# A change to a kernel

A Trainium2 kernel in Tile. Each change is traced through the code before it is run; then its result is given, and at the end why.

## The inputs

From the reference program:

~~~python
D_MODEL = 1024
BATCH = 1
SEQ = 1024
DEPTH = 2
N_MIXERS = 2
N_A = (DEPTH + 1) // 2
N_B = DEPTH // 2
N_META = 16
EXPAND = 2
E_CONV = EXPAND * D_MODEL
CONV_WIDTH = 3
E_MLSTM = EXPAND * D_MODEL
N_HEADS = 4
DV = E_MLSTM // N_HEADS
DK = DV // 2
QK = N_HEADS * DK
CHUNK = 64
RMS_EPS = 1e-6
kernel_name = "hybrid_shortconv_mlstm_interleaved"
_drawn_inputs = setup_inputs
def setup_inputs(seed: int = 0) -> dict:
    key = jax.random.key(seed)
    ks = jax.random.split(key, 12)
    f32 = jnp.float32
    x = jax.random.normal(ks[0], (BATCH, SEQ, D_MODEL), f32)
    meta_tokens = jax.random.normal(ks[1], (N_META, D_MODEL), f32)
    norm_w = 1.0 + 0.05 * jax.random.normal(ks[2], (DEPTH, D_MODEL), f32)
    conv_in_w = jax.random.normal(ks[3], (N_A, D_MODEL, 4 * E_CONV), f32) * D_MODEL ** -0.5
    conv_w = jax.random.normal(ks[4], (N_A, CONV_WIDTH, E_CONV), f32) * CONV_WIDTH ** -0.5
    conv_out_w = jax.random.normal(ks[5], (N_A, E_CONV, D_MODEL), f32) * E_CONV ** -0.5
    n_in = 2 * QK + 3 * E_MLSTM + 2 * N_HEADS
    mlstm_in_w = jax.random.normal(ks[6], (N_B, D_MODEL, n_in), f32) * D_MODEL ** -0.5
    i_bias = 0.1 * jax.random.normal(ks[7], (N_B, N_HEADS), f32)
    f_bias = jnp.linspace(3.0, 6.0, N_HEADS, dtype=f32)[None, :] + 0.1 * jax.random.normal(ks[8], (N_B, N_HEADS), f32)
    mlstm_gate_b = jnp.concatenate([i_bias, f_bias], axis=-1)
    mlstm_head_norm_w = 1.0 + 0.05 * jax.random.normal(ks[9], (N_B, E_MLSTM), f32)
    mlstm_out_w = jax.random.normal(ks[10], (N_B, E_MLSTM, D_MODEL), f32) * E_MLSTM ** -0.5
    final_norm_w = 1.0 + 0.05 * jax.random.normal(ks[11], (D_MODEL,), f32)
    return {"x": x, "meta_tokens": meta_tokens, "norm_w": norm_w, "conv_in_w": conv_in_w,
            "conv_w": conv_w, "conv_out_w": conv_out_w, "mlstm_in_w": mlstm_in_w,
            "mlstm_gate_b": mlstm_gate_b, "mlstm_head_norm_w": mlstm_head_norm_w,
            "mlstm_out_w": mlstm_out_w, "final_norm_w": final_norm_w}
def setup_inputs(seed=0):
    import zlib
    import numpy as np
    out = dict(_drawn_inputs(seed))
    spreads = {}
    factors = {'mlstm_head_norm_w': 4.128}
    for name, (base, spread) in spreads.items():
        noise = np.random.default_rng([zlib.crc32(name.encode()), seed]).standard_normal(out[name].shape)
        drawn = base * np.exp(spread * noise) if base else spread * noise
        out[name] = __import__('jax').numpy.asarray(drawn.astype(out[name].dtype))
    for name, factor in factors.items():
        out[name] = (out[name] * factor).astype(out[name].dtype)
    return out
~~~

## The kernel

This version passes the check below. Parts that the changes do not touch are left out, as marked.

~~~python
from contextlib import ExitStack
from copy import copy
from functools import partial
import concourse.bass as bass
import concourse.tile as tile
from concourse import bass_isa, mybir
from concourse._compat import with_exitstack
F32 = mybir.dt.float32
F16 = mybir.dt.float16
I32 = mybir.dt.int32
AF = mybir.ActivationFunctionType
ALU = mybir.AluOpType
# ... lines 13 to 15 left out
P = 128
D = 1024
KT = D // P
# ... lines 19 to 21 left out
TH = TOK // 2
# ... lines 23 to 29 left out
HALF = 512
# ... lines 31 to 42 left out
def trunk(ctx, tc, hx, wci, wco, wqk, wv, woz, wg, wmo, cw, nw, gb, hnw, fnw, out):
    nc = tc.nc
    const = ctx.enter_context(tc.tile_pool(name="const", bufs=1))
    small = ctx.enter_context(tc.tile_pool(name="small", bufs=4))
    wraw = ctx.enter_context(tc.tile_pool(name="wraw", bufs=3))
    wsum = ctx.enter_context(tc.tile_pool(name="wsum", bufs=2))
    whl = ctx.enter_context(tc.tile_pool(name="whl", bufs=5))
    big = ctx.enter_context(tc.tile_pool(name="big", bufs=1))
# ... lines 51 to 62 left out
    def block_scale(mx, t, name):
        e = exponent(mx, name)
        s = small.tile([P, 1], F32, tag="s", name=f"s_{name}", bufs=8)
        inv = small.tile([P, 1], F32, tag="inv", name=f"inv_{name}", bufs=8)
# ... lines 67 to 69 left out
    def times(a, b, name, tag="ds"):
        t = small.tile([P, 1], F32, tag=tag, name=name, bufs=8)
# ... lines 72 to 75 left out
    def split(dst, raw, s, eng=None, only=("hi", "lo")):
        hi, lo = dst
# ... lines 78 to 87 left out
    class Unit:
        def __init__(self, src, name, a21=False, layer=None, plain=False):
            self.src, self.name, self.a21, self.layer, self.plain, self.left = src, name, a21, layer, plain, 5
            self.ops, self.r, self.mx, self.rooms, self.sums, self.raws = {}, None, None, {}, [], None
        def put(self, raw, names, tag, only=("hi", "lo")):
            n = raw.shape[1]
            if tag not in self.rooms:
                self.rooms[tag] = tuple(whl.tile([P, 2, 512], F16, tag=x, name=f"{x}{tag}_{self.name}") for x in ("whi", "wlo"))
            t = self.rooms[tag]
            split(pair(t, slice(None), slice(0, n)), raw, self.s, only=only)
            for i, x in enumerate(names):
                self.ops[x] = pair(t, slice(None), i)
        def load(self, which=(0, 1)):
            self.r = self.r or [None, None]
            for i in which:
                r = self.raws[i] if self.raws else wraw.tile([P, 2, 512], F32, tag="raw", name=f"r{i}_{self.name}")
                nc.sync.dma_start(r, self.src[:, 2 * i : 2 * i + 2])
                self.r[i] = r
        def largest(self, which=(0, 1)):
# ... lines 107 to 110 left out
        def largest_in(self, *quarters):
            if self.mx is None:
                self.mx = small.tile([P, 4], F32, tag="mx4", name=f"mx_{self.name}", bufs=1)
            for i in quarters:
                absmax(self.mx[:, i : i + 1], self.r[i // 2][:, i % 2, :])
        def scales(self):
# ... lines 117 to 122 left out
                self.sums.append(wsum.tile([P, 2, 512], F32, tag="sum", name=f"s{i}_{self.name}"))
# ... lines 124 to 127 left out
        def operands(self, step, *only):
            only = only or ("hi", "lo")
            if step == "a":
                self.put(self.r[0], ("P1", "P2"), step, only)
            elif step == "b":
                self.put(self.sums[0], ("P6", "P5"), step, only)
            elif step == "c":
                self.put(self.sums[1], ("P7", "P3"), step, only)
            elif self.a21:
                self.put(self.r[1], ("A21", "P4"), step, only)
            else:
                self.put(self.r[1][:, 1:2, :], ("P4",), step, only)
        def stages(self):
            if self.plain:
                for stage in (self.load, self.largest, self.scales):
                    stage()
                    yield
                self.put(self.r[0], ("P1", "P2"), "a")
                yield
                self.put(self.r[1], ("A21", "P4"), "d")
                yield
                return
            if self.r is None:
                self.load()
            if self.mx is None:
                self.largest()
            self.scales()
# ... lines 155 to 157 left out
            for step in "abcd":
                self.operands(step)
                yield
    class GateUnit:
        def __init__(self, src, name):
            self.src, self.name, self.left = src, name, 2
        def stages(self):
            raw = wraw.tile([P, 2, 512], F32, tag="raw", name=f"raw_{self.name}")[:, 0, :]
# ... lines 166 to 170 left out
            self.w = whl.tile([P, 2, 512], F16, tag="whi", name=f"whl_{self.name}").rearrange("p a (k c) -> p (a k) c", c=128)
# ... lines 172 to 197 left out
    class Operands:
        def __init__(self, groups, spare=None, s=None, t1=0):
            self.first = t1
# ... lines 201 to 205 left out
        def hi(self, x, i, gs=None):
            for g in gs or range(len(self.q)):
                o, q = self.dst[g][x][0], self.q[g][i]
                if self.s is None:
                    nc.scalar.copy(o, q)
                else:
                    nc.scalar.activation(o, q, AF.Identity, scale=self.s)
        def lo(self, x, i, gs=None, eng=None):
# ... lines 214 to 227 left out
        def t1(self, eng=None, gs=None):
            self.sub(self.first, 1, 0, eng, gs)
        def t2(self, eng=None):
            self.sub(4, 3, self.first, eng)
        def t3(self, eng=None):
            self.sub(1, 3, 1, eng)
        def t4(self, eng=None):
            self.sub(2, 2, 4, eng)
    def moving_ops(groups, s, eng=None):
        u = Operands(groups, None, s)
        u.put("P1", 0)
        u.put("P2", 2)
        u.t1()
        u.put("P3", 3)
        u.t3(eng)
        u.t2()
        u.put("P6", 4)
        u.put("P5", 0)
        u.put("P7", 1)
        u.t4(eng)
        u.put("P4", 2)
# ... lines 249 to 297 left out
    with tc.tile_pool(name="rise", bufs=1, space=PSUM) as p:
# ... lines 299 to 301 left out
    ident16 = const.tile([P, P], F16, name="ident16")
# ... lines 303 to 322 left out
        def __init__(self, tmp, acc, n, blocks, name, sums=None):
# ... lines 324 to 356 left out
    class Normed:
        def __init__(self, pool, i, cols, name, spare=None):
            self.i, self.cols = i, cols
            n = cols[0].stop - cols[0].start
            self.rooms = tiles = [pool.tile([P, 2, 2, 2, n], F32, name=f"u32_{name}_{r}") for r in range(2)]
# ... lines 362 to 368 left out
        def gain(self, x, gs=(0, 1)):
            for q, hv, w in self.tiles(x, gs):
                nc.scalar.activation(q, hv, AF.Identity, scale=w)
        def scale(self, x, rs, gs=(0, 1), eng=None):
# ... lines 373 to 377 left out
    class Squares:
# ... lines 379 to 383 left out
        def square(self):
            nh, hv = self.quarters.pop(0)
            if self.sums[nh] is not None:
                sq = self.pool.tile([P, 2, self.w], F32, tag="sq", name=f"sq_{self.name}", bufs=3)
                self.squares.append((nh, sq))
            else:
                self.sums[nh] = sq = self.room[:, nh]
                self.terms[nh].append(sq)
            nc.scalar.activation(sq, hv, AF.Square)
        def add(self, eng):
            nh, sq = self.squares.pop(0)
            o = self.sums[nh]
            eng.tensor_tensor(out=o, in0=o, in1=sq, op=ALU.add)
        def total(self, rstd, nh):
            blocks = rstd.blocks // 2
            terms = self.terms[nh] + [sq for n, sq in self.squares if n == nh]
            self.terms[nh], self.squares = [], [x for x in self.squares if x[0] != nh]
            return [partial(rstd.add, t[:, m, b * rstd.n : (b + 1) * rstd.n], (nh * blocks + b,), False) for t in terms for m in range(2) for b in range(blocks)]
    def pool(stack, name, **kw):
        return stack.enter_context(tc.tile_pool(name=name, reuse_waits="tile", **{"bufs": 1, **kw}))
# ... lines 404 to 413 left out
    with ExitStack() as l0:
        psum = pool(ps0, "ps0", bufs=4, space=PSUM)
        cpp = pool(l0, "cp0", bufs=4, side="right")
# ... lines 417 to 422 left out
            return psum.tile([P, 2, 512], F32, tag="acc", name=name)
# ... lines 424 to 429 left out
        uo0 = [[tuple(p.tile([P, 2, TH], F16, name=f"u0_{r}_{x}_{i}") for x in ("hi", "lo")) for i in range(len(OPS))] for r, p in enumerate((kept_pool, ub_b))]
# ... lines 431 to 441 left out
        with ExitStack() as n0:
            nt = pool(n0, "nt0")
            b12 = tuple(nt.tile([P, 4, TH], F16, name=f"b12_{x}") for x in ("hi", "lo"))
            u32 = Normed(nt, 0, cols, "a")
            u = Operands(
                [
                    (q, {"B12": pair(b12, slice(None), slice(2 * r, 2 * r + 2)), **dict(zip(OPS, uo0[r]))})
                    for r, q in enumerate(u32.quarters)
                ],
                u32.spare,
            )
            rstds = [Rstd(nt, flat(acc_tile(f"psn{nh}")), TH // 5, 5, f"a{nh}") for nh in range(2)]
            held = [u32.quarters[kt % 2][kt // 4 * 2 + 1][:, kt // 2 % 2] for kt in range(KT)]
# ... lines 455 to 459 left out
            def total(nh, kts):
                for kt in kts:
                    rstds[nh].add(held[kt], range(5), kt == KT - 1)
            def product(name, *terms):
                acc = acc_tile(f"{name}_xc0")
                for n, (a, b) in enumerate(terms):
                    feed(
                        spans(acc), lambda kt: pair(unit.ops[a], slice(None), slice(kt * P, (kt + 1) * P)),
# ... lines 468 to 470 left out
            with by_hand(mybir.EngineType.PE):
# ... lines 472 to 481 left out
                rstds[0].root()
# ... lines 483 to 485 left out
                rs0 = rstds[0].back()
                u32.scale(0, rs0, (0,))
# ... lines 488 to 492 left out
                u32.gain(2, (1,))
                squares(1, (6, 7))
                u32.scale(0, rs0, (1,))
                plus(6, 7)
                u32.scale(2, rs0, (1,), nc.gpsimd)
                total(1, (5, 7))
                step()
                u.hi("P1", 0)
                rstds[1].root()
                u.lo("P1", 0)
                u.hi("P2", 2, (1,))
                rs1 = rstds[1].back()
            with by_hand():
                u.lo("P2", 2, (1,), nc.gpsimd)
                u32.scale(2, rs0, (0,))
                u.hi("P2", 2, (0,))
                u.lo("P2", 2, (0,))
# ... lines 510 to 512 left out
                c11 = product("c11", ("P1", "P1"), ("P2", "P2"))
                c21 = product("c21", ("A21", "P1"), ("P4", "P2"))
                u32.gain(3)
                u32.scale(3, rs1, eng=nc.gpsimd)
                u32.scale(1, rs1)
                u.hi("B12", 1)
                u.lo("B12", 1)
                u.hi("P3", 3)
                u.lo("P3", 3)
                c22 = product("c22", ("A21", "B12"), ("P4", "P3"))
                c12 = product("c12", ("P1", "B12"), ("P2", "P3"))
# ... lines 524 to 530 left out
                u.hi("P6", 4)
                u.lo("P6", 4)
                step()
                u.hi("P5", 0)
                u.lo("P5", 0)
# ... lines 536 to 538 left out
                u.t4(nc.gpsimd)
                u.hi("P7", 1)
                u.lo("P7", 1)
                step()
                step()
                u.hi("P4", 2)
                u.lo("P4", 2)
        tmp = pool(t0, "tmp0")
        gt = tuple(tmp.tile([P, 7, 2, TH], F16, name=f"g_{x}") for x in ("hi", "lo"))
        def project(name, on11, on12, on21, on22):
            unit = take(name)
            ops = unit.ops
# ... lines 551 to 553 left out
            def run(x, acc, fresh):
                i = OPS.index(x)
                feed(spans(acc), lambda kt: pair(ops[x], slice(None), slice(kt * P, (kt + 1) * P)), lambda kt, c: pair(uo0[kt // 2][i], slice(None), kt % 2, c), 4, fresh)
            x = acc_tile(f"x_{name}")
            w = acc_tile(f"w_{name}")
            run("P1", x, True)
            p1 = copy_out(x, ds, "p1", name)
            run("P2", w, True)
            on11(w, ds, p1)
            step()
            run("P6", x, False)
            u2 = copy_out(x, ds, "u2", name)
            run("P5", w, True)
            p5 = copy_out(w, ds, "p5", name)
            step()
            run("P7", x, False)
# ... lines 570 to 572 left out
            run("P3", w, False)
            on12(w, ds, u2)
            step()
            run("P4", x, False)
# ... lines 577 to 579 left out
        def conv_tile(j, g, between):
# ... lines 581 to 594 left out
            if j == NJ - 1:
                for un in range(2):
                    units[f"co3_{un}"].largest()
# ... lines 598 to 617 left out
        class Lane:
            def __init__(self, ops, new, pieces, quarter):
                self.ops, self.new, self.pieces, self.quarter = ops, new, pieces, quarter
        def add_product(name, groups, inv_g, copies, hook=None, direct_in=None, order=None):
            by_products = isinstance(inv_g, dict)
            taken = {}
            for un, gi in order or [(un, gi) for un in range(2) for gi in range(len(groups))]:
                lanes = groups[gi]
                if un not in taken:
                    unit = units.pop(f"{name}_{un}") if by_products else take(f"{name}_{un}")
                    taken[un] = unit.ops, None if by_products else times(unit.inv, inv_g, f"ds_{name}_{un}")
# ... lines 629 to 631 left out
                ops, ds = taken[un]
                if by_products:
                    ds = inv_g[un, gi]
                def run(op, lanes, accs, fresh):
                    for lane, acc in zip(lanes, accs):
                        for pieces in lane.pieces(acc):
                            for n in range(6):
                                (q, kt), passes = ((n // 2, n % 2), ((0, 0), (1, 0), (0, 1))) if by_products else ((n % 3, n // 3), PASSES)
                                a, b = passes[q]
                                for o, m, cols, opens in pieces:
                                    mm(
                                        o, ops[op][a][:, kt * 256 + m * P : kt * 256 + (m + 1) * P], lane.ops[op][b][:, kt, cols],
                                        fresh and opens and n == 0, n == 5,
                                    )
                                    fill()
# ... lines 647 to 659 left out
                def done(i, *quarters):
                    if hook:
                        hook(un, gi, i, [(nh, lane.quarter(un, mh, nh)) for mh, nh in quarters for lane in lanes])
                    elif i in ("P2", "P5", "P3"):
                        step()
                x, w = tiles("x"), tiles("w")
                run("P1", lanes, x, True)
                via_copy(lanes, x, 0, 0, "p1")
                done("P1")
                run("P2", lanes, w, True)
                direct(lanes, w, 0, 0)
                done("P2", (0, 0))
                run("P6", lanes, x, False)
                via_copy(lanes, x, 0, 1, "u2")
                done("P6")
                if len(lanes) == 1 and not order:
                    w = tiles("v")
                run("P5", lanes, w, True)
                direct(lanes, w, 1, 1)
                done("P5")
                run("P7", lanes, x, False)
                via_copy(lanes, x, 1, 1, "u3")
                done("P7", (1, 1))
                run("P3", lanes, w, False)
                direct(lanes, w, 0, 1)
                done("P3", (0, 1))
                run("P4", lanes, x, False)
                direct(lanes, x, 1, 0)
                done("P4", (1, 0))
        def whole_lane(ops, m):
            return Lane(
                ops, lambda name: used(acc_tile(name)),
# ... lines 692 to 694 left out
        def part_lane(ops, split):
            n = split[0].stop - split[0].start
            return Lane(
                ops, lambda name: acc_tile(name)[:, :, :n],
# ... lines 699 to 711 left out
        def group_ops(G, g32, mxg):
            s, inv = block_scale(mxg, WT, f"g{G}")
            if G == 3:
                flat = g32.rearrange("p e a n -> p e (a n)")
                for cs, ops in zip(SPLIT0, part_ops):
                    moving_ops([([flat[:, 2 * kh : 2 * kh + 2, c] for kh in range(2) for c in cs], ops)], s, nc.gpsimd)
# ... lines 718 to 725 left out
        for j in range(NJ):
            jj = j % 4
            if jj == 0:
                g_new = tmp.tile([P, 4, 2, TH], F32, tag="g32", name=f"g32_{j}")
                m_new = small.tile([P, 4], F32, tag="mxg", name=f"mxg_{j}", bufs=2)
            if j == NJ - 1:
                early = pool(ahead, "ahead", side="right")
                for un in range(2):
                    unit = units[f"co3_{un}"]
                    unit.raws = [early.tile([P, 2, 512], F32, name=f"early_{un}_{i}") for i in range(2)]
                    unit.load()
# ... lines 737 to 751 left out
        uo = tuple(ub.tile([P, 7, 4, HALF], F16, name=f"u1_{x}") for x in ("hi", "lo"))
        um = ub.tile([P, KT, 48], F16, name="um")
# ... lines 754 to 757 left out
        free = [t for ops in uo0[0] for t in ops]
        def kept_tile(dtype=F16, n=TOK):
# ... lines 760 to 777 left out
        def plain(ops, mh, kt, sl=slice(0, P)):
            x = (("P1", "P2"), ("A21", "P4"))[mh][kt // 4]
            o = (kt % 4) * P
            return pair(ops[x], slice(None), slice(o + sl.start, o + sl.stop))
        def meta_products(ops, pm, opened=False):
            for mh in range(2):
                for kt in range(KT):
                    w = plain(ops, mh, kt)
                    first, last = mh == 0 and kt == 0, mh == 1 and kt == KT - 1
                    mm(pm[:, mh * 48 : (mh + 1) * 48], w[0], um[:, kt, :], first and not opened, False)
                    mm(pm[:, mh * 48 : mh * 48 + NMETA], w[1], um[:, kt, 0:NMETA], False, last)
        def meta_keys(pm, name):
            pm = pm.rearrange("p (m n) -> p m n", m=2)
            k32 = small.tile([P, 2, NMETA], F32, tag="k32", name=name, bufs=2)
# ... lines 792 to 795 left out
        dram = l1.enter_context(tc.tile_pool(name="dram1", bufs=1, space=DRAM))
# ... lines 797 to 811 left out
        units["co3_1"].rooms = {"a": room("P7"), "b": room("P4"), "c": room("P3"), "d": room("P6")}
        ds3 = {}
        for un in range(2):
# ... lines 815 to 817 left out
            else:
                unit.scales()
                for i in range(4):
                    unit.sum(i)
                unit.operands("a")
                unit.operands("d")
# ... lines 824 to 829 left out
        nt = pool(l0, "nt1", side="right")
        sqs = [Squares(nt, 264 - 8 * part, f"b{part}") for part in range(2)]
        u32 = Normed(nt, 1, halves, "b", [x.room.rearrange("p a b n -> p (a b n)")[:, : 2 * HALF].rearrange("p (a n) -> p a n", a=2) for x in sqs])
        u = Operands(
            [(q, {x: pair(uo, slice(None), i, slice(2 * r, 2 * r + 2)) for i, x in enumerate(OPS)}) for r, q in enumerate(u32.quarters)],
            u32.spare,
        )
        m32 = nt.tile([P, KT, NMETA], F32, name="m32")
        k_unit, q_unit, v_unit = units.pop("k0"), units.pop("q0"), units["v0_0"]
        k_unit.load()
        q_unit.load((0,))
        pool_, vector = nc.gpsimd, nc.vector
        rstds, rs, at = [None, None], [None, None], [None, None]
        def square(part):
            sqs[part].square()
        def add(part, eng):
            sqs[part].add(eng)
        def totals(part, nh, then=None, behind=0):
            if rstds[part] is None:
                rstds[part] = Rstd(nt, flat(acc_tile(f"psm{part}")), (88, 128)[part], (6, 4)[part], f"b{part}")
            fillers.extend([lambda: None] * behind)
            for nh in (nh,) if then is None else (nh, then):
                fillers.extend(sqs[part].total(rstds[part], nh))
        def rooted(part):
            while fillers:
                fill()
            rstds[part].root()
        def spread(part):
            at[part] = rstds[part].spread()
        def copied(part):
            rs[part] = nt.tile([P, at[part].shape[1]], F32, name=f"rs_b{part}")
# ... lines 861 to 863 left out
        def scale(x, part, gs, eng=None):
            u32.scale(x, tokens(rs[part] if eng else at[part], part), gs, eng)
        def meta_columns():
            nc.gpsimd.tensor_tensor(out=m32, in0=h[:, :, meta], in1=rs[0][:, None, meta].broadcast_to([P, KT, NMETA]), op=ALU.mult)
            nc.gpsimd.tensor_tensor(out=m32, in0=m32, in1=nws[1][:, :, None].broadcast_to([P, KT, NMETA]), op=ALU.mult)
            split((um[:, :, 0:NMETA], um[:, :, 32 : 32 + NMETA]), m32, None)
        def table(func=AF.Sqrt):
            nc.scalar.activation(root, eps, func)
        k_sum, q_sum = k_unit.sum, q_unit.sum
        first, second, both = (0,), (1,), (0, 1)
        co3 = units["co3_1"].operands
        plan = {
            (0, 0, "P2"): [(square, 0), (k_unit.largest, (0,))],
            (0, 0, "P6"): [(table,)],
            (0, 0, "P5"): [(k_unit.largest, (1,))],
            (0, 0, "P7"): [(co3, "b", "hi")],
            (0, 0, "P3"): [(square, 0), (square, 0)],
            (0, 0, "P4"): [(k_unit.scales,), (square, 0), (co3, "b", "lo")],
            (1, 0, "P1"): [(add, 0, pool_), (co3, "c", "hi")],
            (1, 0, "P2"): [(square, 0), (co3, "c", "lo")],
            (1, 0, "P5"): [(add, 0, pool_)],
            (1, 0, "P7"): [(add, 0, vector)],
# ... lines 886 to 904 stand in the diff
            for act, *given in plan.get((un, part, name), ()):
                act(*given)
        with by_hand(mybir.EngineType.PE):
            add_product(
                "co3", [[part_lane(o, c)] for o, c in zip(part_ops, SPLIT0)], ds3, copy_two, hook,
                lambda un, part, tag: un == part == 1 and tag == "u3", [(un, part) for part in range(2) for un in range(2)],
            )
            acc = {x: acc_tile(f"{x}0") for x in "qk"}
            pg = acc_tile("pg")
            def gate_terms(o, terms, first, last):
                w = g_unit.w
                for i, (kt, hi, lo) in enumerate(terms):
                    mm(o, w[:, kt, :], hi, first and i == 0, False)
                    fill()
                    mm(o[:64], w[:, kt, 0:64], lo, False, last and i == len(terms) - 1)
                    fill()
            def gates_of(c, x, k0, first=False, last=False):
                gate_terms(pg[:, c], [(k0 + k, *pair(u_ops[x], slice(None), k)) for k in range(4)], first, last)
            unit_of = {"k": k_unit, "q": q_unit}
            def run(which, x, i, fresh=False):
                ops = unit_of[which].ops[x]
                feed(
                    [(acc[which][:, i], slice(None))], lambda kt: pair(ops, slice(None), slice(kt * P, (kt + 1) * P)),
                    lambda kt, c: pair(u_ops[x], slice(None), kt, c), 4, fresh,
                )
            def copy_acc(which, i, t):
                nc.scalar.activation(t, acc[which][:, i], AF.Identity, scale=qkv)
            def axpy(which, i, t):
                nc.vector.scalar_tensor_tensor(out=t, in0=acc[which][:, i], scalar=qkv, in1=t, op0=ALU.mult, op1=ALU.add)
            more = rs[0][:, :HALF]
            of = {("k", 0, 0): w_tiles[0], ("q", 0, 0): w_tiles[1], ("k", 1, 1): w_tiles[2], ("q", 1, 1): more, ("k", 0, 1): w_tiles[0], ("q", 0, 1): w_tiles[1]}
            def kept(which, mh, nh):
                v = of[which, mh, nh]
                keep(kept_at(which, mh, nh), v)
                if which == "q":
                    for c, run in ((1, slice(CHUNK, HALF)),) if nh == 0 else ((2, slice(0, CHUNK)), (3, slice(CHUNK, HALF))):
                        nc.scalar.copy(qd[c][:, mh], v[:, run])
# ... lines 942 to 964 stand in the diff
            copy_acc("q", 0, of["q", 0, 0])
            u.hi("P5", 0)
            run("k", "P2", 1, True)
            axpy("k", 1, of["k", 0, 0])
            u.t3(pool_)
            u.t2()
            run("q", "P2", 1, True)
            u.hi("P3", 3)
# ... lines 973 to 981 stand in the diff
            run("k", "P5", 1, True)
            copy_acc("k", 1, of["k", 1, 1])
            run("q", "P5", 1, True)
# ... lines 985 to 992 stand in the diff
            k_unit.rooms["d"] = [t[:, :1024].rearrange("p (a n) -> p a n", a=2) for t in sq_rooms[:2]]
            q_unit.rooms["d"] = [sq_rooms[2][:, i * 512 : (i + 1) * 512].rearrange("p (a n) -> p a n", a=1) for i in range(2)]
# ... lines 995 to 1001 stand in the diff
            gate, real = sqs[0].room.rearrange("p a b n -> p (a b n)")[: 32 + NH, :TOK], slice(NMETA, TOK)
            m, e_row, logf, b, i_row = (rows[i][:NH] for i in (0, 1, 3, 4, 5))
            ga = rows[3][32 : 32 + NH]
            zero, ne = rs[1][:NH, : CHUNK + NMETA], left[0][:NH, :NC]
            for cols, src in ((real, pg.rearrange("p c n -> p (c n)")), (meta, pgm)):
                nc.scalar.activation(gate[:, cols], src[: 32 + NH], AF.Identity, scale=dsg[: 32 + NH], bias=gb_sb[: 32 + NH])
                nc.vector.scalar_tensor_tensor(out=gate[:, cols], in0=src[64 : 96 + NH], scalar=dsg[: 32 + NH], in1=gate[:, cols], op0=ALU.mult, op1=ALU.add)
            logi, gf = gate[:NH], gate[32 : 32 + NH]
            u.hi("P4", 2)
# ... lines 1011 to 1018 stand in the diff
            nc.vector.memset(zero, 0.0)
            v_unit.scales()
            v_unit.sum(0)
            v_unit.sum(1)
            run("k", "P6", 0)
            copy_acc("k", 0, of["k", 0, 1])
            nc.scalar.activation(ga, ga, AF.Ln, bias=1.0)
            table(AF.Exp)
            axpy("k", 1, of["k", 0, 1])
            nc.vector.scalar_tensor_tensor(out=logf, in0=gf, scalar=0.0, in1=ga, op0=ALU.min, op1=ALU.subtract)
# ... lines 1029 to 1034 stand in the diff
            for s in seg:
                nc.vector.tensor_tensor_scan(out=b[:, s], data0=logf[:, s], data1=zero[:, : s.stop - s.start], initial=0.0, op0=ALU.add, op1=ALU.add)
            kept("k", 0, 1)
            v_unit.operands("a", "hi")
            run("k", "P7", 0)
            axpy("k", 0, of["k", 1, 1])
            nc.vector.tensor_tensor(out=e_row, in0=m, in1=b, op=ALU.subtract)
            nc.sync.dma_start(e_d, e_row)
            a_row, w_row = logi, gate[32 : 32 + NH]
            for c, s in enumerate(seg[: NC - 1]):
                nc.vector.tensor_scalar(out=ne[:, c : c + 1], in0=e_row[:, s.stop - 1 : s.stop], scalar1=-1.0, scalar2=None, op0=ALU.mult)
            nc.vector.tensor_tensor(out=a_row, in0=logi, in1=b, op=ALU.subtract)
            for s in seg[1:]:
                nc.scalar.activation(i_row[:, s], e_row[:, s], AF.Exp, scale=-1.0, bias=m[:, s.start - 1 : s.start])
            nc.sync.dma_start(i_d[:, seg[1].start :], i_row[:, seg[1].start :])
            dec = decays(0, left[1])
            run("q", "P7", 0)
            for c, s in enumerate(seg[: NC - 1]):
                nc.scalar.activation(w_row[:, s], a_row[:, s], AF.Exp, bias=ne[:, c : c + 1])
            axpy("q", 0, of["q", 1, 1])
            v_unit.operands("a", "lo")
            run("k", "P4", 0)
# ... lines 1057 to 1061 left out
            run("q", "P4", 0)
# ... lines 1063 to 1075 left out
            meta_keys(km, "k32_0")
            v_unit.sum(2)
            v_unit.sum(3)
            for step_ in "bcd":
                v_unit.operands(step_)
        ps0.close()
        psum = pool(l1, "ps1", bufs=4, space=PSUM)
    one = pool(l1, "one1")
    def acc_tile(name):
        return psum.tile([P, 512], F32, tag="acc", name=name)
# ... lines 1086 to 1088 left out
    def w_tile(name):
        return tmp.tile([P, HALF], F32, tag="w", name=name, bufs=4)
    def project(name, sc, on11, on12, on21, on22, fresh_tile=w_tile, tokens_out=False, extra=None, during=None):
        unit = take(name)
        ops, s = unit.ops, unit.s
# ... lines 1094 to 1096 left out
        def run(x, acc, fresh):
            if not tokens_out:
                feed([(acc, slice(None))], lambda kt: pair(ops[x], slice(None), slice(kt * P, (kt + 1) * P)), lambda kt, c: pair(u_ops[x], slice(None), kt, c), 4, fresh)
                return
            for kt in range(4):
                for q, (a, b) in enumerate(PASSES):
                    for t in range(4):
                        mm(
                            acc[:, t * P : (t + 1) * P], u_ops[x][b][:, kt, t * P : (t + 1) * P], ops[x][a][:, kt * P : (kt + 1) * P],
                            fresh and kt == 0 and q == 0 and t == 0, kt == 3 and q == 2,
                        )
# ... lines 1108 to 1116 left out
        run("P1", x, True)
        p1 = copy_out(x, "p1")
        run("P2", w, True)
# ... lines 1120 to 1123 left out
        run("P6", x, False)
        u2 = copy_out(x, "u2")
        run("P5", w, True)
        p5 = copy_out(w, "p5")
        step()
        run("P7", x, False)
# ... lines 1130 to 1132 left out
        run("P3", w, False)
        on12(axpy(w, u2))
        step()
        run("P4", x, False)
        on21(x, ds)
        if extra:
            extra(ops)
# ... lines 1140 to 1142 left out
    v_m, kw_m, p_m = (spots[0].bitcast(F16)[:NR, i : i + n] for i, n in ((0, DV), (DV, 256), (DV + 256, CHUNK)))
    one_m = one.tile([NR, 1], F16, name="one_m")
# ... lines 1145 to 1148 left out
    ones16 = one.tile([P, 1], F16, name="ones16")
    nc.vector.memset(ones16, 1.0)
    def q_or_k(hd, which, ip=None):
# ... lines 1152 to 1166 left out
        def meta_k(ops):
            pm = s_tile(f"km{hd}")[:, :96]
            meta_products(ops, pm)
# ... lines 1170 to 1179 left out
    def score_units(hd, s_q, s_k):
        mx = small.tile([P, 2, 2], F32, tag="mxqk", name=f"mxqk{hd}", bufs=1)
# ... lines 1182 to 1184 left out
        mp = small.tile([P, 2, 2], F32, tag="mp", name=f"mp{hd}", bufs=1)
        nc.gpsimd.partition_all_reduce(mp.rearrange("p a b -> p (a b)"), mx.rearrange("p a b -> p (a b)"), channels=P, reduce_op=bass_isa.ReduceOp.max)
        mq = small.tile([P, 2], F32, tag="mq", name=f"mq{hd}", bufs=1)
        nc.vector.tensor_tensor(out=mq, in0=mp[:, :, 0], in1=mp[:, :, 1], op=ALU.max)
        nc.vector.tensor_scalar(out=mq, in0=mq, scalar1=2.0 ** -40, scalar2=None, op0=ALU.max)
        e = small.tile([P, 2], I32, tag="eqk", name=f"eqk{hd}", bufs=1)
        nc.vector.tensor_scalar(out=e, in0=mq.bitcast(I32), scalar1=0x7F800000, scalar2=None, op0=ALU.bitwise_and)
        c = small.tile([P, 3], F32, tag="cqs", name=f"cqs{hd}", bufs=2)
# ... lines 1193 to 1196 left out
        kq = small.tile([P, 1], F32, tag="kq", name=f"kq{hd}", bufs=2)
# ... lines 1198 to 1203 left out
        hi, lo = t[0:NMETA, cols], t[64 : 64 + NMETA, cols]
# ... lines 1205 to 1211 left out
    def values(hd, at, during):
        v = tuple(at.tile([P, 8, DV], F16, name=f"v{x}_{hd}") for x in ("hi", "lo"))
        kv = small.tile([P, 2], F32, tag="kv", name=f"kv{hd}", bufs=2)
        for un in range(2):
# ... lines 1216 to 1219 left out
            def meta_v(ops):
                pm = s_tile(f"vm{hd}_{un}")[:48, : 2 * P]
                for mh in range(2):
                    for kt in range(KT):
                        w = plain(ops, mh, kt)
                        o = slice(mh * P, (mh + 1) * P)
                        first, last = mh == 0 and kt == 0, mh == 1 and kt == KT - 1
                        mm(pm[:, o], um[:, kt, :], w[0], first, False)
# ... lines 1228 to 1247 left out
        km = small.tile([P, 1], F32, tag="km", name=f"km{hd}", bufs=2)
        nc.vector.tensor_tensor(out=km, in0=kv[:, 0:1], in1=kv[:, 1:2], op=ALU.min)
        fix = small.tile([P, 2], F32, tag="fix", name=f"fix{hd}", bufs=2)
        nc.vector.reciprocal(fix, kv)
        nc.vector.tensor_scalar(out=fix, in0=fix, scalar1=km, scalar2=None, op0=ALU.mult)
        return v, km, fix
    class Attention:
# ... lines 1255 to 1261 left out
        def weighted_keys(self):
# ... lines 1263 to 1267 left out
            for c in range(NC - 1):
                ps = s_tile(f"kw{hd}_{c}")
                room = n32[0][:, 0] if c == 0 else n32[1][:, 1 + c]
                t = tuple(room.bitcast(F16).rearrange("p (x b n) -> p x b n", x=2, b=2)[:, x] for x in range(2))
# ... lines 1272 to 1281 left out
        def decayed_queries(self, c):
            t = tuple(self.at.tile([P, 2, CHUNK], F16, tag=f"qd{x}", name=f"qd{x}{self.hd}_{c}", bufs=2) for x in ("hi", "lo"))
            split(t, qd[c], self.c_q)
            self.qdc[c] = t
        def weights(self, c):
# ... lines 1287 to 1306 left out
            p = tuple(at.tile([P, CHUNK + P], F16, tag=f"p{x}", name=f"p{x}{hd}_{c}", bufs=3) for x in ("hi", "lo"))
# ... lines 1308 to 1319 left out
        def state(self, v, c):
# ... lines 1321 to 1338 left out
            t = tuple(at.tile([P, 2, DV], F16, tag=f"st{x}", name=f"st{x}{hd}_{c}", bufs=2) for x in ("hi", "lo"))
# ... lines 1340 to 1353 left out
            nk = at.tile([P, 2], F32, tag="nk", name=f"nk{hd}_{c}", bufs=2)
# ... lines 1355 to 1381 left out
        def run(self, v, km, fix):
            self.state(v, 0)
            self.own(v, 0)
            self.weights(2)
            self.numerators(0, fix)
            self.state(v, 1)
            self.decayed_queries(2)
            self.own(v, 1)
            self.earlier(1)
            self.numerators(1, fix)
            self.weights(3)
            self.state(v, 2)
            self.decayed_queries(3)
            self.own(v, 2)
            self.earlier(2)
            self.numerators(2, fix)
            self.norms(0, km)
            self.own(v, 3)
            self.earlier(3)
            self.numerators(3, fix)
        def norms(self, half, km):
# ... lines 1403 to 1407 left out
            for vt in range(4):
                sq = ssv if vt == 0 else w_tile(f"sqn{hd}_{half}_{vt}")
                nc.scalar.activation(sq, n[:, vt, :], AF.Square)
                if vt > 0:
                    nc.gpsimd.tensor_tensor(out=ssv, in0=ssv, in1=sq, op=ALU.add)
# ... lines 1413 to 1420 left out
            nc.scalar.activation(den, den, AF.Square, scale=km)
# ... lines 1422 to 1442 left out
        def run(self, which, un, during=None):
            name = f"{'oz'[which]}{self.hd}_{un}"
            fn = AF.Silu if which else AF.Sigmoid
            def done(mh, nh):
                def f(t):
                    nc.scalar.activation(t, t, fn)
                    self.apply(which, un, mh, nh, t)
                return f
            def done_acc(acc, ds):
                t = self.zt(f"f_{name}")
                nc.scalar.activation(t, acc, fn, scale=ds)
                self.apply(which, un, 1, 0, t)
            project(name, lambda unit: unit.ds, done(0, 0), done(0, 1), done_acc, done(1, 1), fresh_tile=self.zt, during=during)
    qk = score_units(0, q_unit.s, k_unit.s)
# ... lines 1457 to 1460 left out
        nc.scalar.activation(t, acc, AF.Identity, scale=ds)
        return t
    def whole_lane(ops, m):
        return Lane(
            ops, acc_tile, lambda acc: [[(acc, m, slice(None), True)]],
            lambda un, mh, nh: h[:, mh * 4 + un * 2 + m, halves[nh]],
        )
    def part_lane(ops, split):
        return Lane(
            ops, lambda name: acc_tile(name).rearrange("p (a n) -> p a n", a=2),
# ... lines 1471 to 1473 left out
    def last_products(gates, zp, gp):
# ... lines 1475 to 1483 left out
        ops, ds = unit.ops, unit.ds
        units[f"mo{hd}_0"].rooms = {"b": room("P1", 0), "c": room("P1", 1), "d": room("P5", 0)}
        step()
        def run(x, acc, fresh):
            feed([(acc, slice(None))], lambda kt: pair(ops[x], slice(None), slice(kt * P, (kt + 1) * P)), lambda kt, c: pair(u_ops[x], slice(None), kt, c), 4, fresh)
# ... lines 1489 to 1496 left out
        gt1 = gp.tile([P, 2, 7, 2, n], F16, name="mg_last")
        gt0 = uo[1][:, 2:6].rearrange("p a b c -> p (a b c)")[:, : 2 * 7 * 2 * n].rearrange("p (x o k c) -> p x o k c", x=2, o=7, k=2)
        gs = {}
        for part, g, (spare, first) in ((1, gt1, rooms32("P6", 0)), (0, gt0, rooms32("P3", 0))):
            ops_g = {x: tuple(g[:, y, i] for y in range(2)) for i, x in enumerate(OPS)}
            gs[part] = Operands([([n32[part][:, 2 * kh : 2 * kh + 2, i * n : (i + 1) * n] for kh in range(2) for i in range(2)], ops_g)], [spare], t1=5)
            gs[part].q[0].append(first)
        places = [qd[c] for c in range(1, NC)] + rooms32("P7", 0)
        sums = {}
        squares = [r for x in ("P2", "P4") for r in rooms32(x, 0)]
# ... lines 1507 to 1509 left out
        rstds = {p: Rstd(fq, s_tile(f"rf{p}"), 128, 4, f"f{p}", psf[:, 16 * p :]) for p in parts}
        adds = {0: [], 1: []}
        def square(part, quarter, by_ones=False):
# ... lines 1513 to 1516 left out
            sq = sums[part, nh] if fresh else squares.pop(0)
            nc.scalar.activation(sq, hv, AF.Square)
            if by_ones:
                late.append((nh, sq))
            elif not fresh:
                adds[part].append((sums[part, nh], sq))
        def add(part, eng):
            to, sq = adds[part].pop(0)
            eng.tensor_tensor(out=to, in0=to, in1=sq, op=ALU.add)
            squares.append(sq)
        def total(part, nh, term=None):
            term = sums[part, nh] if term is None else term
            for m in range(2):
                rstds[part].add(term[:, m], range(2 * nh, 2 * nh + 2), m == 1)
# ... lines 1531 to 1534 left out
        def gain(part, kt, nh=None):
            for k in (kt, kt + 1):
                o = place(k, slice(part * HALF, (part + 1) * HALF) if nh is None else quarter(part, nh))[:, 0]
                nc.scalar.activation(o, o, AF.Identity, scale=fnw_sb[:, k : k + 1])
# ... lines 1539 to 1546 left out
        with by_hand(mybir.EngineType.PE):
            following = units[f"mo{hd}_1"]
            following.load()
            x, w = acc_tile("x_z_last"), acc_tile("w_z_last")
            run("P1", x, True)
            p1 = copy_out(x, "p1")
            run("P5", w, True)
# ... lines 1554 to 1556 left out
            run("P6", x, False)
# ... lines 1558 to 1560 left out
            run("P3", w, False)
# ... lines 1562 to 1564 left out
            run("P7", x, False)
# ... lines 1566 to 1568 left out
            run("P2", v, True)
# ... lines 1570 to 1574 left out
            run("P4", x, False)
# ... lines 1576 to 1579 left out
            gs[1].put("P1", 0)
            gs[1].put("P2", 2)
            ds_of = {(0, 0): times(units[f"mo{hd}_0"].inv, inv1, "ds_last_00")}
            gs[1].put("P6", 4)
# ... lines 1584 to 1586 left out
            def put(part, name):
                gs[part].put(name, {"P1": 0, "P2": 2, "P6": 4, "P5": 5, "P7": 1, "P3": 3, "P4": 2}[name])
# ... lines 1589 to 1600 left out
            def squares_of(part, n):
                for _ in range(n):
                    square(part, todo[part].pop(0))
            def finish1():
                for nh in range(2):
                    total(1, nh, sums[1, nh])
                rstds[1].root()
            cols1 = slice(HALF, 2 * HALF)
            def back1():
                rs_part1.append(rstds[1].back(spots[1][:, :HALF]))
# ... lines 1611 to 1618 left out
            pool_, vector = nc.gpsimd, nc.vector
            plan = {
                (0, 0, "P1"): [(put, 1, "P5"), (gate,), (gs[1].t4, pool_), (gates.magnitude, 2, 0)],
                (0, 0, "P2"): [(put, 1, "P7")],
                (0, 0, "P6"): [(put, 1, "P3")],
                (0, 0, "P5"): [(gates.magnitude, 3, 0), (put, 1, "P4"), (scale0,)],
                (0, 0, "P7"): [(put, 0, "P1"), (gs[0].t2, pool_), (put, 0, "P2"), (gs[0].t3, pool_)],
                (0, 0, "P3"): [(put, 0, "P6"), (gs[0].t4, pool_)],
                (0, 0, "P4"): [(put, 0, "P5")],
                (0, 1, "P1"): [(put, 0, "P7")],
                (0, 1, "P2"): [(put, 0, "P3")],
                (0, 1, "P6"): [(following.largest_in, 3)],
                (0, 1, "P5"): [(scales_1,), (put, 0, "P4")],
                (0, 1, "P7"): [(step,)],
                (0, 1, "P3"): [(step,)],
                (0, 1, "P4"): [],
                (1, 0, "P1"): [(step,)],
                (1, 0, "P2"): [(step,), (squares_of, 1, 1)],
                (1, 0, "P6"): [(squares_of, 1, 2)],
                (1, 0, "P5"): [(squares_of, 1, 2), (add, 1, pool_)],
                (1, 0, "P7"): [(nc.scalar.activation, root, eps, AF.Sqrt), (squares_of, 1, 1), (add, 1, vector), (add, 1, vector)],
                (1, 0, "P3"): [(squares_of, 1, 1), (add, 1, vector)],
                (1, 0, "P4"): [(squares_of, 0, 2), (squares_of, 1, 1), (add, 1, vector)],
                (1, 1, "P1"): [(add, 1, vector), (squares_of, 0, 2), (gain, 1, 0)],
                (1, 1, "P2"): [(add, 0, pool_), (add, 0, pool_), (squares_of, 0, 1), (gain, 1, 4)],
                (1, 1, "P6"): [(finish1,), (gain, 0, 0)],
                (1, 1, "P5"): [(back1,), (gain, 0, 2, 0), (add, 0, vector), (half, 2)],
                (1, 1, "P7"): [(half, 3), (gain, 0, 4), (add, 0, vector), (total, 0, 0)],
                (1, 1, "P3"): [(half, 6), (gain, 0, 6, 1)],
                (1, 1, "P4"): [],
            }
            def hook(un, gi, name, quarters):
                if (un, gi) == (1, 1) and name != "P2":
                    for q in quarters:
                        square(0, q, name != "P7")
# ... lines 1654 to 1663 left out
            r = rstds[0]
# ... lines 1665 to 1667 left out
            gain(0, 2, 1)
# ... lines 1669 to 1686 left out
    for hd in range(NH):
        with ExitStack() as st:
            ac = pool(st, f"ac{hd}")
            with ExitStack() as st2:
# ... lines 1691 to 1696 left out
                v, km, fix = values(hd, at, (att.weighted_keys, ahead))
                att.run(v, km, fix)
            zp = pool(st, f"zp{hd}", bufs=8)
            mxh = small.tile([P, 8], F32, tag="mxh", name=f"mxh{hd}", bufs=2)
            gates = Gates(hd, lambda name: zp.tile([P, HALF], F32, tag="z", name=name), mxh)
            gates.run(0, 0, lambda: att.norms(1, km))
# ... lines 1703 to 1709 left out
        with ExitStack() as st:
            gp = pool(st, f"gp{hd}")
            gt = tuple(gp.tile([P, 7, 2, HALF], F16, name=f"mg{x}_{hd}") for x in ("hi", "lo"))
# ... lines 1713 to 1769 left out
~~~

## The check

Each version is built for the chip and then run in the instruction-level simulator with its race detector on. The run must end, and the outputs must be finite and agree with the reference within bounds. A version can fail by a data race, a semaphore race, a deadlock, NaN or inf, wrong values, a read of memory that it has not written, or a refusal by the build. The simulator fills memory that was never written with NaN and refuses most reads of bytes that still belong to an earlier tile. Tile gives a tile its slot at its first write; tiles of one tag take their slots in the order in which the code first writes them, while other ready work may be reordered; a deadlock over slots is found when the kernel is built.

## Change 1, to the kernel above

~~~diff
--- before.py
+++ after.py
@@ -886,19 +886,19 @@
             (1, 0, "P3"): [(square, 0), (square, 0)],
             (1, 0, "P4"): [(square, 0), (add, 0, vector), (add, 0, vector), (totals, 0, 1, 0, 20)],
             (0, 1, "P1"): [(u32.gain, 2, first), (k_sum, 0), (k_sum, 1)],
-            (0, 1, "P2"): [(k_unit.operands, "a"), (q_unit.load, (1,)), (square, 1), (u32.gain, 2, second), (q_unit.largest, (0,)), (k_sum, 2)],
+            (0, 1, "P2"): [(k_unit.operands, "a"), (q_unit.load, (1,)), (square, 1), (q_unit.largest, (0,)), (k_sum, 2)],
             (0, 1, "P6"): [(rooted, 0), (k_sum, 3)],
             (0, 1, "P5"): [(spread, 0), (copied, 0), (scale, 0, 0, first), (scale, 2, 0, first, pool_)],
-            (0, 1, "P7"): [(u.hi, "P1", 0, first), (scale, 0, 0, second), (scale, 2, 0, second, pool_), (q_unit.largest, (1,))],
-            (0, 1, "P3"): [(square, 1), (square, 1), (u.hi, "P1", 0, second), (u.lo, "P1", 0, first)],
-            (0, 1, "P4"): [(square, 1), (u.lo, "P1", 0, second), (meta_columns,), (q_unit.scales,)],
-            (1, 1, "P1"): [(u.hi, "P2", 2, first), (add, 1, pool_)],
-            (1, 1, "P2"): [(square, 1), (u.hi, "P2", 2, second), (add, 1, pool_)],
-            (1, 1, "P6"): [(u.lo, "P2", 2, first, pool_), (k_unit.operands, "b")],
-            (1, 1, "P5"): [(add, 1, vector)],
-            (1, 1, "P7"): [(q_unit.operands, "a", "hi"), (u.lo, "P2", 2, second, pool_)],
+            (0, 1, "P7"): [(scale, 0, 0, second), (u.hi, "P1", 0, first)],
+            (0, 1, "P3"): [(square, 1), (square, 1), (u.lo, "P1", 0, first)],
+            (0, 1, "P4"): [(scale, 2, 0, second)],
+            (1, 1, "P1"): [(square, 1), (u.hi, "P1", 0, second), (add, 1, pool_)],
+            (1, 1, "P2"): [(u.lo, "P1", 0, second), (square, 1), (u.hi, "P2", 2, first), (meta_columns,)],
+            (1, 1, "P6"): [(u.hi, "P2", 2, second), (add, 1, pool_), (u.lo, "P2", 2, first)],
+            (1, 1, "P5"): [(add, 1, vector), (q_unit.largest, (1,))],
+            (1, 1, "P7"): [(u.lo, "P2", 2, second), (q_unit.scales,)],
             (1, 1, "P3"): [(totals, 1, 0, None, 4), (square, 1), (square, 1), (add, 1, vector)],
-            (1, 1, "P4"): [(square, 1), (q_unit.operands, "a", "lo"), (totals, 1, 1, 0)],
+            (1, 1, "P4"): [(square, 1), (totals, 1, 1, 0), (k_unit.operands, "b"), (q_unit.operands, "a")],
         }
         def hook(un, part, name, quarters):
             sqs[part].quarters += quarters
@@ -942,23 +942,18 @@
             rooms = [[cpp.tile([P, 528], F32, tag="cp", name=f"c_{x}{i}").bitcast(F16)[:, :1024].rearrange("p (a n) -> p a n", a=2) for i in range(2)] for x in "kq"]
             k_unit.rooms["c"], q_unit.rooms["c"] = rooms
             gates_of(0, "P1", 0, first=True)
-            k_unit.operands("c")
             q_sum(0)
             q_sum(1)
-            u32.gain(3, first)
+            run("k", "P1", 0, True)
+            k_unit.operands("c")
             rooted(1)
-            u32.gain(3, second)
+            u32.gain(3, both)
             gates_of(0, "P2", 4, last=True)
-            q_sum(2)
-            q_sum(3)
-            q_unit.operands("b")
+            copy_acc("k", 0, of["k", 0, 0])
             spread(1)
             copied(1)
             scale(1, 1, both)
             scale(3, 1, both, pool_)
-            run("k", "P1", 0, True)
-            q_unit.operands("c")
-            copy_acc("k", 0, of["k", 0, 0])
             run("q", "P1", 0, True)
             u.t1(gs=first)
             u.t1(gs=second)
@@ -973,9 +968,11 @@
             u.lo("P5", 0)
             axpy("q", 1, of["q", 0, 0])
             kept("k", 0, 0)
-            u.hi("P6", 4)
+            q_unit.operands("b")
             u.lo("P3", 3)
             kept("q", 0, 0)
+            q_sum(2)
+            q_sum(3)
             pgm = rstds[1].acc[:, 512 : 512 + NMETA]
             gate_terms(pgm, [(k, um[:, k, 0:NMETA], um[:, k, 32 : 32 + NMETA]) for k in range(KT)], True, True)
             gates_of(1, "P1", 0, first=True)
@@ -985,8 +982,11 @@
             gates_of(1, "P5", 0)
             gates_of(1, "P3", 4, last=True)
             copy_acc("q", 1, of["q", 1, 1])
+            u.hi("P6", 4)
+            u.t4(pool_)
+            q_unit.operands("c")
             u.lo("P6", 4)
-            u.t4(pool_)
+            run("k", "P3", 1)
             u.hi("P7", 1)
             u.lo("P7", 1)
             sq_rooms = [nt.tile([P, 2, 264], F32, tag="sq", name=f"d_{i}", bufs=3).rearrange("p a n -> p (a n)").bitcast(F16) for i in range(3)]
@@ -995,7 +995,6 @@
             k_unit.operands("d")
             q_unit.operands("d")
             v_unit.load()
-            run("k", "P3", 1)
             rows = [t.rearrange("p a b c n -> p (a b c n)") for t in u32.rooms]
             left = [t[:, 3 * TOK :] for t in rows]
             rows = [t[:, i * TOK : (i + 1) * TOK] for t in rows for i in range(3)]
@@ -1011,8 +1010,6 @@
             u.lo("P4", 2, eng=pool_)
             nc.scalar.activation(ga, gf, AF.Abs)
             run("q", "P3", 1)
-            km = rstds[1].acc[:, 512 + 128 : 512 + 128 + 96]
-            meta_products(k_unit.ops, km, True)
             nc.scalar.activation(ga, ga, AF.Exp, scale=-1.0)
             table(AF.Ln)
             v_unit.largest()
@@ -1029,6 +1026,8 @@
             nc.vector.tensor_tensor_scan(out=m, data0=logf, data1=logi, initial=0.0, op0=ALU.add, op1=ALU.max)
             nc.sync.dma_start(m_d, m)
             run("q", "P6", 0)
+            km = rstds[1].acc[:, 512 + 128 : 512 + 128 + 96]
+            meta_products(k_unit.ops, km, True)
             copy_acc("q", 0, of["q", 0, 1])
             axpy("q", 1, of["q", 0, 1])
             seg = [slice(0 if c == 0 else NMETA + c * CHUNK, NMETA + (c + 1) * CHUNK) for c in range(NC)]
~~~

### Trace

1. The hunks in order.
 - Hunk 1, `plan`, part 1 entries. It drops `(u32.gain, 2, second)`, turns `(scale, 2, 0, second, pool_)` into `(scale, 2, 0, second)` and moves it to (0,1,"P4"). It shifts `u.hi`/`u.lo` of P1 and P2, `meta_columns`, one `square` and one `add`, `q_unit.largest`/`scales`, `k_unit.operands "b"` and `q_unit.operands "a"`. Touched: u32 quarters 0 and 2, `at[0]` in PSUM, tag "sq" (3 slots), whl (5), wsum (2), raw (3).
 - Hunk 2. `run("k","P1",0,True)` and its `copy_acc` move up; `k_unit.operands("c")` comes after that run; `q_sum(2)`, `q_sum(3)` and the q "b" and "c" operands leave this place.
 - Hunk 3. q "b" and `q_sum(2)`, `q_sum(3)` arrive here; `u.hi("P6",4)` leaves.
 - Hunk 4. `u.hi("P6",4)`, `u.t4(pool_)`, q "c", `u.lo("P6",4)`, then `run("k","P3",1)`.
 - Hunk 5 removes the old `run("k","P3",1)`. Hunks 6 and 7 move `km`/`meta_products` from after `run("q","P3",1)` to after `run("q","P6",0)`.

2. Is quarter 2, group 1 still multiplied by the norm weight? The second gain is gone. `gain` writes q from hv with `scale=w`, and a `scale` with an engine follows it. Layer 0 has both forms: `u32.gain(2, (1,))` then `u32.scale(2, rs0, (1,), nc.gpsimd)`, but plain `u32.scale(2, rs0, (0,))` with no gain, and likewise `scale(0, ...)`. The body of `scale` is left out, yet quarter 0 never has a gain in either layer and q would otherwise never be written from hv. So the form without an engine takes hv, w and the row in one go. The new entry drops gain and `pool_` together, while group 0 keeps both. The values agree.

3. What does the fused form read? `tokens(rs[part] if eng else at[part], part)`: now `at[0]`, in PSUM, one PSUM tensor input beside h, as for quarter 0. The Trainium skill's PSUM page lets VectorE take at most one. The operand is legal.

4. Does the longer life of `psm0` jam the "acc" slots? Four slots of two banks each. First writes run x00, w00, x10, w10, psm0, x01, w01, x11, w11, psm1, pg, k0, q0. psm0 is now last read at (0,1,"P4"), before x11 is first written. When w11 comes, psm0, x01 and w01 all have releases that wait only on work of group (0,1). No PE instruction written later is needed for them. No cycle forms.

5. Squares of part 1, by hand. Each group appends quarters nh 0, 1, 1, 0 at P2, P7, P3, P4.
 - (0,1,"P2"): one, the sum for nh 0. "P3": two, the sum for nh 1, then s1 (nh 1).
 - (1,1,"P1"): s2 (nh 0, appended at (0,1,"P4")); the add pops s1.
 - "P2": s3 (nh 0). "P6": the add pops s2. "P5": the add pops s3.
 - "P3": `totals` for nh 0 takes its sum with s2 and s3 in it; then s4, s5 (nh 1), and the add pops s4. "P4": s6 (nh 0), and `totals` takes s5 and s6.
 Eight squares, four adds, two leftovers: each term enters once. At most three sq tiles are needed before an add frees one; s4 waits for s1's add, which is written earlier.

6. Do the operands follow their quarters? P1 first: scale at (0,1,"P5"), hi at "P7", lo at "P3". P1 second: scale at "P7", hi at (1,1,"P1"), lo at "P2". P2 first: scale at (0,1,"P5"), hi at (1,1,"P2"), lo at "P6". P2 second: scale at (0,1,"P4"), hi at "P6", lo at "P7". All eight precede `u.t1`, which overwrites quarter 0, and `u.t4`, which overwrites quarter 2. `meta_columns` needs `rs[0]`, copied at (0,1,"P5"), and fills `um` before the pgm terms read it.

7. Weight units. q r1 is loaded at (0,1,"P2"), `largest((1,))` runs at (1,1,"P5"), `scales` at "P7", operands "a" at "P4": in order. For wsum, k's two sums hold both slots; k "b" at (1,1,"P4") precedes `q_sum(0)`, and `k_unit.operands("c")` precedes `q_sum(2)`. Each new first write finds its releaser earlier in the code.

8. May q "b" run before `q_sum(3)`, which may itself read `sums[0]`? It may if `split` leaves its source alone. The v unit runs operands "a" on r[0] between `v_unit.sum(1)` and `v_unit.sum(2)`, and k runs "a" before `k_sum(2)`, so operands are taken from tiles that later sums still use. Is `sums[0]` complete after two sums? The bodies are partly left out. "b" reads only `self.sums[0]`, two halves of [P, 2, 512], and four sums fill two such tiles. With sums 0 and 1 making S1 and S2 for P5 and P6, it is complete.

9. whl slots: first writes stay k a, k b, q a, q b, then v a. `gates_of(1, "P3", ...)` ends the gate weights before v a. v b, c and d wait for k and q tiles; the last reader of k a is now the moved `meta_products`, still ahead of `v_unit.operands("a", "hi")`. No wait points forward.

10. `run("k","P1",0,True)` earlier: k "a" and u P1 hi and lo exist. k0 needs the slot of x11 or w11 (pg takes a free one); their readers are the `direct` and copy operations of group (1,1), which do not wait for `rooted(1)`. The group opens bank 0 of k0 alone, so it clears no bits of pg or psm1. `copy_acc` writes `w_tiles[0]` after `rooted(1)`. Where `w_tiles` live is left out, so an alias cannot be examined; the next readers, `axpy` and `kept`, are unchanged.

11. P6 and T4: t4 is `sub(2, 2, 4)`, which writes quarter 2 and only reads 4, so `u.lo("P6",4)` after it sees T2 intact. hi P6 follows `u.t2`. `run("q","P6",0)` comes well after both.

12. `run("k","P3",1)` earlier: it adds onto P5 in bank 1 of k0. `copy_acc("k", 1, of["k", 1, 1])` is already written above it, so p5 is taken without P3. k "c" and `u.lo("P3", 3)` are above too. q "c" precedes `run("q","P3",1)`.

13. `meta_products(..., True)` has no first flag. It relies on the pgm group having cleared the bank: pgm is columns 512–527, km 640–735, one 2 KiB bank. `gate_terms(pgm, ..., True, True)` starts with an output over 128 partitions, so all four quadrants are cleared, and no printed first-flag matmul touches that bank afterwards. km's first write per column overwrites, later ones add. The ScalarE and VectorE reads of pgm come before km's writes, and Tile orders same-bank pairs. Readers: `meta_keys(km, "k32_0")` comes later. A21 and P4 in the sq rooms are not rewritten in between; `rows`, `gate`, `zero` and `ne` lie in other tiles.

14. Weighing. No fault was met. The riskiest new access is quarter 2, group 1, scaled without its gain; layer 0's `u32.scale(2, rs0, (0,))` closes it. Next is km in the bank opened by pgm, closed by the pgm group's first matmul. The remainder is what left-out lines could hide: `sum`, `w_tiles`, slot order. The forecast is a pass.

Verdict before the run: it passes the check (chance of passing: 88 in 100).

### Result

The version passed the check.

## Why change 1 passed

A near version deadlocked:

~~~text
DeadlockException: Deadlock detected!
Tile r0_v0_0_10244 (needed by I-10245, InstDMACopy from kernel.py::104) is waiting for a slot of tag 'raw' of pool 'wraw' (bufs=3); all of that tag's slots are held by r0_q0_9469, r1_k0_9467, r1_q0_9753.
Tile s0_q0_10034 (needed by I-10035, InstTensorTensor from kernel.py::127) is waiting for a slot of tag 'sum' of pool 'wsum' (bufs=2); all of that tag's slots are held by s0_k0_9729, s2_k0_9758.
If the tiles on a line above must be live at the same time, raise bufs= for their tag or give some of them another tag.
  line 1765, in kernel: with tile.TileContext(nc, schedule_with_timeline_sim=True) as tc:
~~~

From that version to this one:

~~~diff
--- before.py
+++ after.py
@@ -899,5 +899,5 @@
             (1, 1, "P7"): [(u.lo, "P2", 2, second), (q_unit.scales,)],
             (1, 1, "P3"): [(totals, 1, 0, None, 4), (square, 1), (square, 1), (add, 1, vector)],
-            (1, 1, "P4"): [(square, 1), (q_unit.operands, "a"), (totals, 1, 1, 0)],
+            (1, 1, "P4"): [(square, 1), (totals, 1, 1, 0), (k_unit.operands, "b"), (q_unit.operands, "a")],
         }
         def hook(un, part, name, quarters):
@@ -946,4 +946,5 @@
             q_sum(1)
             run("k", "P1", 0, True)
+            k_unit.operands("c")
             rooted(1)
             u32.gain(3, both)
@@ -964,5 +965,4 @@
             u.t2()
             run("q", "P2", 1, True)
-            k_unit.operands("b")
             u.hi("P3", 3)
             u.lo("P5", 0)
@@ -985,5 +985,4 @@
             u.hi("P6", 4)
             u.t4(pool_)
-            k_unit.operands("c")
             q_unit.operands("c")
             u.lo("P6", 4)
@@ -991,4 +990,9 @@
             u.hi("P7", 1)
             u.lo("P7", 1)
+            sq_rooms = [nt.tile([P, 2, 264], F32, tag="sq", name=f"d_{i}", bufs=3).rearrange("p a n -> p (a n)").bitcast(F16) for i in range(3)]
+            k_unit.rooms["d"] = [t[:, :1024].rearrange("p (a n) -> p a n", a=2) for t in sq_rooms[:2]]
+            q_unit.rooms["d"] = [sq_rooms[2][:, i * 512 : (i + 1) * 512].rearrange("p (a n) -> p a n", a=1) for i in range(2)]
+            k_unit.operands("d")
+            q_unit.operands("d")
             v_unit.load()
             rows = [t.rearrange("p a b c n -> p (a b c n)") for t in u32.rooms]
@@ -1011,9 +1015,4 @@
             v_unit.largest()
             nc.vector.memset(zero, 0.0)
-            sq_rooms = [nt.tile([P, 2, 264], F32, tag="sq", name=f"d_{i}", bufs=3).rearrange("p a n -> p (a n)").bitcast(F16) for i in range(3)]
-            k_unit.rooms["d"] = [t[:, :1024].rearrange("p (a n) -> p a n", a=2) for t in sq_rooms[:2]]
-            q_unit.rooms["d"] = [sq_rooms[2][:, i * 512 : (i + 1) * 512].rearrange("p (a n) -> p a n", a=1) for i in range(2)]
-            k_unit.operands("d")
-            q_unit.operands("d")
             v_unit.scales()
             v_unit.sum(0)
~~~

The easiest break was slots. Tag `sum` has two, and k's sums fill them. `q_sum(0)` makes the first write of `s0_q0`, so it needs one of k's two slots back; k's first sum tile is last read by `k_unit.operands("b")`. The passing plan writes that at (1,1,"P4"), ahead of `q_sum(0)`; `k_unit.operands("c")` stands ahead of `q_sum(2)`.

The near version has "b" after `run("q", "P2", 1, True)` and "c" after `u.t4(pool_)`, both behind the q sums that need their slots. Its message shows this: `s0_q0` waits while `s0_k0` and `s2_k0` hold the tag. Its two "d" operands also follow `v_unit.load()` and `v_unit.largest()`. They read the second raw tiles, and `r0_v0_0` waits while `r1_k0` and `r1_q0` hold slots. The third holder, `r0_q0`, is likely kept by q's stalled sums. In the passing version both "d" operands precede the load.

The rule, from the message and Tile's slot rule: when all of its tag's slots are held, a first write waits until a tile of its tag is released. It deadlocks if that release is held behind the waiting write. That an engine's fixed order holds k's "b" behind `q_sum(0)` is likely; the message names no such pair, and `by_hand` is left out. The build found this, so no program reached a chip.

The trace in hindsight. The forecast was right, and step 7 decided it: `k "b" at (1,1,"P4") precedes q_sum(0)`, with "c" before `q_sum(2)`. It named no raw slots for `v_unit.load()`; the near message shows that risk, and "d" ahead of the load closes it.

Step 4 is likely false in "w10, psm0, x01": `totals` queues 20 no-ops, and `mm` precedes `fill()`, so `x01` is written before `psm0`, unless `Rstd`'s left-out constructor writes there. The slot conclusion stands.

Step 2 rested on `scale`'s left-out body, step 8 on `sum`'s, step 10 on `w_tiles`. The pass settles these for the simulator; the names `s0_k0` and `s2_k0` support step 8's two sum tiles.

To carry over. When operand preparation is moved in a Tile kernel, check for each tag that the last reader of the tile giving up its slot is written ahead of the first write that needs it, or at least is not held behind that write, above all where later work on the same engine depends on that write.
